# A change to a kernel

A Trainium2 kernel in Tile. Each change is traced through the code before it is run; then its result is given, and at the end why.

## The inputs

From the reference program:

~~~python
D_MODEL = 1024
BATCH = 1
SEQ = 256
DEPTH = 1
HG_HEADS = 8
HG_DK = 128
HG_DV = 128
HG_WIDTH = HG_HEADS * HG_DK
HG_VWIDTH = HG_HEADS * HG_DV
HG_CHUNK = 64
NORM_EPS = 1e-5
RW_HEAD = 64
RW_HEADS = D_MODEL // RW_HEAD
RW_WIDTH = RW_HEADS * RW_HEAD
DECAY_LORA = 64
AAA_LORA = 64
MV_LORA = 32
GATE_LORA = 128
RW_LN_EPS = 64e-5
RW_SPLITS = (RW_WIDTH, RW_WIDTH, RW_WIDTH, DECAY_LORA, DECAY_LORA, AAA_LORA, GATE_LORA)
RW_COLS = 3 * RW_WIDTH + 2 * DECAY_LORA + AAA_LORA + GATE_LORA
IN_SPLITS = (HG_WIDTH, HG_WIDTH, HG_WIDTH, HG_VWIDTH, HG_VWIDTH, RW_COLS, D_MODEL, D_MODEL)
IN_COLS = 3 * HG_WIDTH + 2 * HG_VWIDTH + RW_COLS + 2 * D_MODEL
N_EXPERTS = 32
TOP_K = 4
D_EXPERT = D_MODEL
SWIGLU_ALPHA = 1.702
SWIGLU_LIMIT = 7.0
MOE_BLOCK = 256
DN_ALPHA = (2 * DEPTH) ** 0.25
DN_BETA = (8 * DEPTH) ** -0.25
kernel_name = 'hgrn2_rwkv7_gated_moe_deepnorm_encoder'
~~~

The reference program's inputs, by name, type and shape:

~~~text
x: float32 [1, 256, 1024]
w_in: float32 [1, 1024, 10560]
hg_lb_logits: float32 [1, 1024]
hg_norm_w: float32 [1, 128]
rw_mu: float32 [1, 3392]
rw_w0: float32 [1, 2, 1024]
rw_w_up: float32 [1, 2, 64, 1024]
rw_a0: float32 [1, 1024]
rw_a_up: float32 [1, 64, 1024]
rw_g_up: float32 [1, 128, 1024]
rw_k_k: float32 [1, 1024]
rw_k_a: float32 [1, 1024]
rw_r_k: float32 [1, 16, 64]
rw_lnx_w: float32 [1, 1024]
rw_lnx_b: float32 [1, 1024]
rw_v_down: float32 [0, 1024, 32]
rw_v_up: float32 [0, 32, 1024]
rw_v0: float32 [0, 1024]
proj_a: float32 [1, 1024, 1024]
proj_b: float32 [1, 1024, 1024]
w_out: float32 [1, 1024, 1024]
ln1_g: float32 [1, 1024]
ln1_b: float32 [1, 1024]
router_w: float32 [1, 1024, 32]
router_b: float32 [1, 32]
moe_w1: float32 [1, 32, 1024, 2048]
moe_b1: float32 [1, 32, 2048]
moe_w2: float32 [1, 32, 1024, 1024]
moe_b2: float32 [1, 32, 1024]
ln2_g: float32 [1, 1024]
ln2_b: float32 [1, 1024]
~~~

## The kernel

This version passes the check below. Parts that the changes do not touch are left out, as marked.

~~~python
import math
from contextlib import ExitStack
import concourse.bass as bass
import concourse.tile as tile
from concourse import mybir
from concourse._compat import with_exitstack
F32 = mybir.dt.float32
F32R = mybir.dt.float32r
BF16 = mybir.dt.bfloat16
I32 = mybir.dt.int32
AF = mybir.ActivationFunctionType
OP = mybir.AluOpType
PSUM = bass.MemoryType.PSUM
P = 128
S = 256
D = 1024
KT = 8
KAPPA = math.exp(-0.5)
ALPHA = 2.0 ** 0.25
NE = 32
C_HQ, C_FF, C_FB, C_HI, C_OG = 0, 1024, 2048, 3072, 4096
C_RW = 5120
C_LORA = C_RW + 3072
C_GA, C_GB = 8512, 9536
STEPS = 8
QUARTER = 90.0
NW = 3
RB = 3
LA = 3
NG = 4
def rb(h):
    return 64 * (1 - h)
def qb(h, d):
    return rb(h) + (32 if d == 0 else 0)
def qk(h, d):
    return rb(h) + (0 if d == 0 else 32)
@with_exitstack
def tile_encoder(ctx: ExitStack, tc: tile.TileContext, A, out):
    nc = tc.nc
    V, SC, G, T = nc.vector, nc.scalar, nc.gpsimd, nc.tensor
    const = ctx.enter_context(tc.tile_pool(name="const", bufs=1))
    jp = const.tile([P, P], I32, name="jp")
    G.iota(jp, pattern=[[1, P]], base=0, channel_multiplier=-1)
    ident = const.tile([P, P], F32, name="ident")
    V.tensor_scalar(ident, jp, 0.0, None, op0=OP.is_equal)
    tri = const.tile([P, P], F32, name="tri")
    V.tensor_scalar(tri, jp, 0.0, None, op0=OP.is_gt)
    ones = const.tile([P, P], F32, name="ones")
    V.memset(ones, 1.0)
    w_in = A["w_in"][0]
    def rsqrt(pool, src, n, scale, eps, floor=False):
        s = pool.tile([P, n], F32, name="nw_s")
        if floor:
            V.tensor_scalar(s, src, eps, None, op0=OP.max)
        else:
            V.tensor_scalar(s, src, scale, eps, op0=OP.mult, op1=OP.add)
        y = pool.tile([P, n], F32, name="nw_y")
        t = pool.tile([P, n], F32, name="nw_t")
        V.tensor_scalar(y.bitcast(I32), s.bitcast(I32), 1, None, op0=OP.logical_shift_right)
# ... lines 60 to 66 left out
    ps = front.enter_context(tc.tile_pool(name="ps", bufs=3, space=PSUM))
    fc = front.enter_context(tc.tile_pool(name="fc", bufs=1))
    def bank(tag, bufs=None):
        return ps.tile([P, 512], F32, name="bank_" + tag, tag=tag, bufs=bufs)
    bd, bs, bc, bh, by = (lambda t=t, n=n: bank(t, n) for t, n in (("d", 3), ("p", 1), ("c", 2), ("h", 1), ("y", 1)))
    def cp(eng, out, in_):
        if eng is SC:
            SC.activation(out, in_, AF.Copy)
        else:
            eng.tensor_copy(out, in_)
    late = ctx.enter_context(tc.tile_pool(name="late", bufs=1, side="right"))
    X = late.tile([P, KT, S], F32, name="xT0", tag="r", bufs=4)
    obT = late.tile([P, KT, S], F32, name="obT", tag="r", bufs=4)
    oaT = late.tile([P, KT, S], F32, name="oaT", tag="r", bufs=4)
    ring = front.enter_context(tc.tile_pool(name="ring", bufs=3))
    def split(hi, lo, src, eng):
        SC.activation(hi, src, AF.Copy)
        eng.tensor_tensor(out=lo, in0=src, in1=hi.bitcast(F32), op=OP.subtract)
    hlp = [None]
    recent = [None]
    def run_all(gen):
        try:
            while True:
                next(gen)
        except StopIteration as s:
            return s.value
    def dense(*args, **kw):
        return run_all(dense_parts(*args, **kw))
    def dense_parts(w, c0, mov, tok=False, tiles=(0, 1)):
# ... lines 96 to 98 left out
        for kh in range(2):
            wt = ring.tile([P, 4, 256], F32, name="wt")
            recent[0] = nc.sync.dma_start(out=wt, in_=w[512 * kh:512 * kh + 512, c0:c0 + 256].rearrange("(k p) n -> p k n", p=P))
            for kq in range(2):
                wq = wt[:, 2 * kq:2 * kq + 2, :]
                if pair:
                    wh = hlp[0].tile([P, 2, 256], F32R, name="wh")
                    wl = hlp[0].tile([P, 2, 256], F32R, name="wl")
# ... lines 107 to 121 left out
    ld = tc.alloc_tile_pool(name="ld", bufs=1)
    x_tok = ld.tile([P, 2, D], F32, name="x_tok")
# ... lines 124 to 126 left out
    prm = ld.tile([P, P], F32, name="prm")
# ... lines 128 to 145 left out
    for k in range(0, KT, 2):
        b = bd()
        for kk in range(2):
            for t in range(2):
                T.transpose(out=b[:, kk * 256 + t * P:kk * 256 + (t + 1) * P],
                            in_=x_tok[:, t, (k + kk) * P:(k + kk + 1) * P], identity=ident)
        cp((V, SC)[k // 2 % 2], X[:, k:k + 2, :], b.rearrange("p (k s) -> p k s", k=2))
    nrow = n
    b = bs()
    T.transpose(out=b[:, :nrow], in_=prm[:nrow, :], identity=ident[:nrow, :nrow])
    pv = fc.tile([P, nrow], F32, name="pv")
    V.tensor_copy(pv, b[:, :nrow])
    hm = fc.tile([P, nrow], F32, name="hm")
    V.tensor_scalar(hm, pv, 0.5, None, op0=OP.mult)
    om = fc.tile([P, nrow], F32, name="om")
# ... lines 161 to 163 left out
    id64 = fc.tile([P, 64], F32, name="id64")
    V.tensor_tensor(out=id64, in0=ident[:, 0:64], in1=ident[:, 64:128], op=OP.add)
    blk = fc.tile([P, P], F32, name="blk")
    V.memset(blk, 0.0)
    V.memset(blk[0:64, 0:64], 1.0)
    V.memset(blk[64:128, 64:128], 1.0)
    jm = ld.tile([P, 32], F32, name="jm")
# ... lines 171 to 173 left out
    smask = fc.tile([P, 2, 64], F32, name="smask")
# ... lines 175 to 178 left out
    umask = fc.tile([P, 4], I32, name="umask")
# ... lines 180 to 183 left out
    half = fc.tile([P, 2], F32, name="half")
    m16 = fc.tile([P, 32], F32, name="m16")
    V.memset(m16, 0.0)
    pi = fc.tile([P, 1], I32, name="pi")
    G.iota(pi, pattern=[[0, 1]], base=0, channel_multiplier=1)
    V.tensor_scalar(pi, pi, 16, None, op0=OP.bitwise_and)
# ... lines 190 to 195 left out
    reset = fc.tile([P, S], F32, name="reset")
    V.memset(reset, 1.0)
    V.memset(reset[:, 0:S:32], 0.0)
    ii = ld.tile([P, 2, 32], I32, name="ii")
    G.iota(ii[:, 0, :], pattern=[[0, 32]], base=0, channel_multiplier=1)
    G.iota(ii[:, 1, :], pattern=[[1, 32]], base=0, channel_multiplier=0)
    xo = ld.tile([P, 32], I32, name="xo")
    V.tensor_tensor(out=xo, in0=ii[:, 0, :], in1=ii[:, 1, :], op=OP.bitwise_xor)
    V.tensor_scalar(xo, xo, 31, None, op0=OP.bitwise_and)
    lmask = fc.tile([P, 6, 32], I32, name="lmask")
    V.tensor_scalar(lmask[:, 0, :], xo, 0, None, op0=OP.is_equal)
    xs = ld.tile([P, 32], I32, name="xs")
    for l in range(5):
        V.tensor_scalar(xs, xo, l, None, op0=OP.logical_shift_right)
        V.tensor_scalar(lmask[:, l + 1, :], xs, 1, None, op0=OP.is_equal)
    gb1 = late.tile([P, 16], F32, name="gb1")
    V.tensor_copy(gb1, pv[:, row["g1"]:row["g1"] + 16])
    rwt = late.tile([P, KT, NE], F32, name="rwt")
    nc.scalar.dma_start(out=rwt, in_=A["router_w"][0].rearrange("(k p) e -> p k e", p=P))
    rbt = late.tile([P, NE], F32, name="rbt")
    rsrc = A["router_b"][0]
    nc.scalar.dma_start(out=rbt, in_=bass.AP(tensor=rsrc.tensor, offset=rsrc.offset, ap=[[0, P], [1, NE]]))
    def col(t, name, j=0):
        return t[:, row[name] + j:row[name] + j + 1]
    hl = pv[:, row["hl"]:row["hl"] + 8]
    sm = fc.tile([P, 4, 8], F32, name="sm")
    V.tensor_tensor(out=sm[:, 0], in0=hl, in1=hl, op=OP.subtract)
    SC.activation(sm[:, 1], sm[:, 0], AF.Exp)
    V.reciprocal(sm[:, 0], sm[:, 1])
    V.tensor_tensor(out=sm[:, 2], in0=sm[:, 0], in1=sm[:, 1], op=OP.mult)
    lbt = fc.tile([P, 2, 8], F32, name="lbt")
    V.tensor_tensor(out=lbt[:, 0], in0=sm[:, 2], in1=sm[:, 2], op=OP.subtract)
    V.tensor_scalar(lbt[:, 1], lbt[:, 0], -0.5, 0.5, op0=OP.mult, op1=OP.add)
    V.tensor_tensor(out=lbt[:, 0], in0=lbt[:, 0], in1=lbt[:, 1], op=OP.add)
    ld.release()
    bias = late.tile([P, 4, 768], BF16, name="bias")
    sel = late.tile([P, 32], BF16, name="sel")
    V.tensor_tensor(out=sel, in0=ident[:, 0:32], in1=ident[:, 64:96], op=OP.add)
    V.tensor_tensor(out=sel, in0=sel, in1=ident[:, 96:128], op=OP.add)
    def split_biases(tmp, g):
        bg = bias[:, g]
        fg = tmp.tile([P, 2, STEPS, 2, 32], F32, name="BK").rearrange("p d i s t -> p (d i s t)")[:, :768]
        for c0, src in ((0, A["moe_b1"][0]), (512, A["moe_b2"][0])):
            n = src.shape[1] // 4
            with tc.issue_after(recent[0].ins):
                nc.scalar.dma_start(out=fg[:, c0:c0 + n], in_=bass.AP(tensor=src.tensor, offset=src.offset + 32 * g * n,
                                                                      ap=[[0, 4], [n, 32], [1, n]]))
        SC.activation(bg, fg, AF.Copy)
        V.tensor_tensor(out=fg, in0=fg, in1=bg, op=OP.subtract)
        SC.activation(bg[64:128], fg[64:128], AF.Copy)
        V.tensor_tensor(out=bg[96:128], in0=fg[96:128], in1=bg[96:128], op=OP.subtract)
    sh = front.enter_context(tc.tile_pool(name="sh", bufs=1))
    pads = [fc.tile([P, S + 2], F32, name=f"pad{i}") for i in range(2)]
# ... lines 249 to 251 left out
    def shift(dst, src, name, j=0, n=P):
        pad = pads[npad[0] % 2]
        npad[0] += 1
        cp(SC, pad[:n, 1:S + 1], src)
        t1 = sh.tile([P, S], F32, name="sh_t")
        SC.activation(t1[:n], src, AF.Copy, scale=col(om, name, j)[:n])
        s = sh.tile([P, S], F32, name="sh_s")
        V.tensor_tensor(out=s[:n], in0=pad[:n, 0:S], in1=pad[:n, 2:S + 2], op=OP.add)
        V.scalar_tensor_tensor(out=dst, in0=s[:n], scalar=col(hm, name, j)[:n], in1=t1[:n],
                               op0=OP.mult, op1=OP.add)
    def sigmoid(dst, src, bias=None):
        SC.activation(dst, src, AF.Tanh, scale=0.5, **({} if bias is None else dict(bias=bias)))
        V.tensor_scalar(dst, dst, 0.5, 0.5, op0=OP.mult, op1=OP.add)
    lora = fc.tile([P, 3, S], F32, name="lora")
    b = lora1
    shift(lora[:, 0, :], b[:, :S], "muw")
    shift(lora[:64, 1, :], b[:64, S:], "mua", n=64)
    SC.activation(lora[:, 0, :], lora[:, 0, :], AF.Tanh)
    b = lora2
    shift(lora[:, 2, :], b[:, S:], "mug")
    sigmoid(lora[:, 2, :], lora[:, 2, :])
    done = set()
    box = {}
    def dense_stream(rw, tmp, hp):
# ... lines 276 to 284 left out
        for t_ in ("A", "B"):
            g = late.tile([P, 2, 512], F32, name="gate2", tag=t_)
# ... lines 287 to 289 left out
        for n, t_ in enumerate(("kt", "k0", "sq", "sg")):
            yield from gate_part(C_GA + 256 * n, [tmp.tile([P, 512], F32, name="gate", tag=t_)])
            split_biases(tmp, n)
        done.add("gates")
    def prepare_stream(rw, tmp):
        for c in range(4):
            yield ("at", c * QUARTER + 15)
            yield ("need", f"run{c - 2}")
            yield ("need", f"k{c}")
            yield from rwkv_prepare(c, rw, tmp)
    def mix_stream(hp):
        for c in range(4):
            yield ("at", c * QUARTER + 50)
            yield ("need", f"in{c}")
            yield from hgrn_mix(c, hp)
            done.add(f"mix{c}")
        hp.release()
        pools["s"] = ctx.enter_context(tc.tile_pool(name="ringS", bufs=1, side="right")), 2
        done.add("ring")
    def run_stream(rw, W):
        for c in range(4):
            yield ("at", c * QUARTER + 70)
            yield ("need", f"inv{c}")
            yield from rwkv_run(c, rw, W)
            done.add(f"run{c}")
# ... lines 315 to 337 left out
    def rwkv_columns(qi, rw, tmp):
        kt = tmp.tile([P, 2, S], F32, name="kt")
        AS = late.tile([P, 2, 2, S], F32, name="AS", tag="A")
        vT = rw.tile([P, 2, S], F32, name="vT")
        box[f"col{qi}"] = kt, AS, vT
        def column(i, dst):
            b = yield from dense_parts(w_in, C_RW + 1024 * i + 256 * qi, X)
            for r in range(2):
                shift(dst[:, r], b[:, r * S:(r + 1) * S], "mu", 8 * i + 2 * qi + r)
            done.add("krv"[(1, 0, 2).index(i)] + str(qi))
        for i in (1, 0, 2):
            yield from column(i, (AS[:, :, 1], kt, vT)[i])
    def rwkv_prepare(qi, rw, tmp):
        kt, AS, vT = box[f"col{qi}"]
        L = [late.tile([P, 2, 16, 64], F32, name="L", tag="l", bufs=4) for _ in range(2)]
        Y = rw.tile([P, 16, 32], F32, name="Y", bufs=2)
        bon = rw.tile([P, 2, S], F32, name="bon", bufs=2)
        BS = rw.tile([P, 2, STEPS - 1, 2, 64], F32, name="BS", bufs=2)
        scl = rw.tile([P, 2, 2, STEPS - 1], F32, name="scl", bufs=2)
        vt = rw.tile([P, 2, 2, P], F32, name="vt", bufs=2)
        box[f"prep{qi}"] = L, Y, vt, bon, BS, scl
        cq = slice(256 * qi, 256 * qi + 256)
        wup = tmp.tile([P, 256], F32, name="wup")
        nc.scalar.dma_start(out=wup, in_=A["rw_w_up"][0].rearrange("a l n -> (a l) n")[:, cq])
        aup = tmp.tile([64, 256], F32, name="aup")
        nc.scalar.dma_start(out=aup, in_=A["rw_a_up"][0][:, cq])
        KB = late.tile([P, 2, 2, S], F32, name="KB", tag="B")
        k0 = tmp.tile([P, 2, S], F32, name="k0")
        sq = tmp.tile([P, 2, S], F32, name="sq")
# ... lines 367 to 378 left out
        for r in range(2):
            for t in range(2):
                for h in range(2):
                    n = 4 * r + 2 * t + h
                    T.matmul(b[64 * h:64 * h + 64, r * S + t * P:r * S + (t + 1) * P],
                             lhsT=rs[:, n:n + 1].to_broadcast([P, 64]), rhs=ident, start=True, stop=True)
        V.tensor_tensor(out=AS[:, :, 0], in0=k0, in1=b.rearrange("p (r s) -> p r s", r=2), op=OP.mult)
        sqb = tmp.tile([P, 2, S], F32, name="sqb", tag="sq")
# ... lines 387 to 389 left out
        for t in range(2):
            for r in range(2):
                T.transpose(out=b[:, (2 * t + r) * P:(2 * t + r + 1) * P], in_=vT[:, r, t * P:(t + 1) * P], identity=ident)
        cp(V, vt.rearrange("p t r c -> p (t r c)"), b)
        yield 1
        def pair(r):
# ... lines 396 to 398 left out
            sg = tmp.tile([P, 2, S], F32, name="sg", tag="sg")
            b = bs()
            for d in range(2):
                T.matmul(b[:, d * S:(d + 1) * S], lhsT=wup[64 * d:64 * d + 64, cj],
                         rhs=lora[64 * d:64 * d + 64, 0, :], start=True, stop=True)
                SC.activation(sg[:, d, :], b[:, d * S:(d + 1) * S], AF.Tanh, scale=0.5,
                              bias=col(hm, "w0", 8 * d + j))
            V.tensor_scalar(sg, sg, 0.5, 0.5, op0=OP.mult, op1=OP.add)
            at = tmp.tile([P, S], F32, name="at")
            b = bs()
            T.matmul(b[:, :S], lhsT=aup[:, cj], rhs=lora[:64, 1, :], start=True, stop=True)
            sigmoid(at, b[:, :S], col(hm, "a0", j))
            yield 1
# ... lines 412 to 422 left out
            ee = late.tile([P, 2048], F32, name="ee", tag="e")
# ... lines 424 to 427 left out
            E = ee[:, 0:1024].rearrange("p (a s) -> p a s", a=4)
            csv = cs.rearrange("p (c t) -> p c t", t=32)
            V.scalar_tensor_tensor(out=E[:, 1:3, :].rearrange("p d (c t) -> p (d c) t", t=32),
                                   in0=csv[:, :, 31:32].to_broadcast([P, 16, 32]), scalar=-0.5, in1=csv,
                                   op0=OP.mult, op1=OP.add)
            V.tensor_tensor(out=E[:, 0:4:3, :], in0=E[:, 1:3, :], in1=sg, op=OP.subtract)
            yield 2
            hc = tmp.tile([P, 2, 7], F32, name="hc")
# ... lines 436 to 438 left out
            sc_ = scl[:, r]
            SC.activation(sc_, hc, AF.Exp, scale=-0.5 * KAPPA)
            EXB = ee[:, 1024:1536].rearrange("p (a s) -> p a s", a=2)
            SC.activation(EXB[:, 0], E[:, 1], AF.Exp, scale=KAPPA)
            SC.activation(EXB[:, 1], E[:, 3], AF.Exp, scale=-KAPPA)
            SC.activation(E[:, 0:2], E[:, 0:2], AF.Exp, scale=-KAPPA)
            SC.activation(E[:, 2:4], E[:, 2:4], AF.Exp, scale=KAPPA)
            yield 2
            BK = tmp.tile([P, 2, STEPS, 2, 32], F32, name="BK")
# ... lines 448 to 481 left out
        def inverse():
            ee = late.tile([P, 2048], F32, name="ee", tag="e")
            Q = ee[:, 0:512].rearrange("p (n t) -> p n t", n=16)
            N = tmp.tile([P, 16, 16], F32, name="N", tag="k0")
            R = tmp.tile([P, 64], F32, name="R")
            RS = tmp.tile([P, 16, 32], F32, name="RS", tag="sg")
            def blocks(ap, q, d):
                v = ap.rearrange("p n (u t) -> p t u n", u=2)
                return v if d == 0 else v[:, ::-1, ::-1, :]
# ... lines 491 to 512 left out
            XB = ee[:, 512:1024].rearrange("p (n t) -> p n t", n=16)
# ... lines 514 to 540 left out
    def rwkv_run(qi, rw, W):
        L, Y, vt, bon, BS, scl = box[f"prep{qi}"]
        gup = rw.tile([P, 256], F32, name="gup")
# ... lines 544 to 549 left out
        def values(i):
            for d in range(2):
                c = 7 - i if d else i
                for h in range(2):
                    cp(SC, W[qk(h, d):qk(h, d) + 32, i % NW, :, 2 * h + d, :],
                       vt[32 * (c % 4):32 * (c % 4) + 32, c // 4, :, 64 * h:64 * h + 64])
        def outputs(i):
            for r in range(2):
                for h in range(2):
                    for d in range(2):
                        c = 7 - i if d else i
                        T.matmul(yv[32 * (c % 4):32 * (c % 4) + 32, c // 4, r, h, :], lhsT=L[h][:, d, 8 * r + i, 32:64],
                                 rhs=W[:, i % NW, r, 2 * h + d, :], start=c % 4 not in begun, stop=i >= 6 and r + h == 2)
                        begun.add(c % 4)
        def step_operand(i):
            Zi = rw.tile([P, 2, 2, 2, 64], F32, name="Z", bufs=3)
            b = bc()
            bv = b[:, :256].rearrange("p (r c) -> p r c", r=2)
            for r in range(2):
                T.transpose(out=bv[:, r, :], in_=BS[:, r, i].rearrange("p d t -> p (d t)"), identity=ident)
            for h in range(2):
                hs = slice(64 * h, 64 * h + 64)
                for r in range(2):
                    if r:
                        for d in range(2):
                            SC.activation(Zi[hs, r, h, d], id64[hs], AF.Copy, scale=scl[hs, r, d, i:i + 1])
                    else:
                        G.tensor_tensor(out=Zi[hs, r, h], in0=id64[hs].unsqueeze(1).to_broadcast([64, 2, 64]),
# ... lines 578 to 581 left out
        def chain():
# ... lines 583 to 588 left out
            for i in range(STEPS):
# ... lines 590 to 593 left out
                yield 0.7
                g_ps = bc()
                for r in range(2):
                    for h in range(2):
# ... lines 598 to 601 left out
                g = rw.tile([P, 2, 64], F32, name="gs")
                cp(V, g, g_ps[:, 0:128].rearrange("p (r v) -> p r v", r=2))
                yield 0.7
                u_ps = bc()
                for r in range(2):
                    for h in range(2):
# ... lines 608 to 615 left out
                if i == STEPS - 1:
                    outputs(i)
                    break
                b = bc()
                s_ps = b[:, 0:256].rearrange("p (r d v) -> p r d v", r=2, d=2)
                for r in range(2):
# ... lines 622 to 630 left out
        def finish():
            st = rw.tile([P, 8, 6], F32, name="gn_st")
            mv = rw.tile([P, 8, 2], F32, name="gn_mv")
# ... lines 634 to 636 left out
            for n in range(8):
                V.bn_aggr(mv[:, n, :], st[:, n, :])
            yield 1
            rs = rsqrt(rw, mv[:, :, 1], 8, 1.0, 64e-5)
            yn = rw.tile([P, 4, P], F32, name="yn", tag="Z", bufs=3)
            ynv = yn.rearrange("p a (h v) -> p (a h) v", h=2)
            for n in range(8):
                V.tensor_scalar(ynv[:, n, :], yg[:, n, :], mv[:, n, 0:1], rs[:, n:n + 1],
                                op0=OP.subtract, op1=OP.mult)
            yield 2
            b = bc()
            for r in range(2):
                for t in range(2):
                    T.transpose(out=b[:, r * S + t * P:r * S + (t + 1) * P], in_=yn[:, 2 * t + r, :], identity=ident)
            b2 = bc()
            for r in range(2):
                j = 2 * qi + r
                T.matmul(b2[:, r * S:(r + 1) * S], lhsT=gup[:, r * P:(r + 1) * P], rhs=lora[:, 2, :],
                         start=True, stop=True)
                V.scalar_tensor_tensor(out=bon[:, r], in0=b[:, r * S:(r + 1) * S], scalar=col(pv, "lw", j),
# ... lines 657 to 662 left out
    def hgrn_in(g, hp):
        N2 = 2 * S
        q = hp.tile([P, N2], F32, name="hq", tag="hq")
        FT = hp.tile([P, 2, N2], F32, name="FT")
        b = yield from dense_parts(w_in, C_HQ + 256 * g, X)
        cp(V, q, b)
        for d, c in ((1, C_FF), (0, C_FB)):
            b = yield from dense_parts(w_in, c + 256 * g, X)
            SC.activation(FT[:, d], b, AF.Tanh, scale=0.5)
            for hh in range(2):
                f = FT[:, d, hh * S:(hh + 1) * S]
                jj = 2 * g + hh
                SC.activation(f, f, AF.Identity, scale=lbt[:, 1, jj:jj + 1], bias=lbt[:, 0, jj:jj + 1])
        done.add(f"f{g}")
        vt = hp.tile([P, 2, 256], F32, name="hv")
        og = hp.tile([P, N2], F32, name="og")
# ... lines 679 to 682 left out
        b = yield from dense_parts(w_in, C_OG + 256 * g, X)
        SC.activation(og, b, AF.Tanh, scale=0.5)
        V.scalar_tensor_tensor(out=og, in0=og, scalar=1.0, in1=b, op0=OP.add, op1=OP.mult)
        done.add(f"og{g}")
    def hgrn_mix(g, hp):
        N2 = 2 * S
        q, FT, vt, og = box[f"in{g}"]
        QQ = hp.tile([P, 2, N2], F32, name="QQ")
        KK = hp.tile([P, 2, N2], F32, name="KK")
        V.tensor_tensor(out=QQ, in0=FT, in1=q.unsqueeze(1).to_broadcast([P, 2, N2]), op=OP.mult)
        V.tensor_scalar(KK[:, ::-1, :], FT, -1.0, 1.0, op0=OP.mult, op1=OP.add)
        As = hp.tile([P, 4, 32], F32, name="As")
        Am = hp.tile([P, 2, 2, S], F32, name="Am")
        def pick(tt, h):
            base = tt[:, 0, :]
            return bass.AP(tensor=base.tensor, offset=base.offset,
                           ap=[base.ap[0], [2 * h, N2 // (2 * h)], [N2 + h, 2], [1, h]])
        def tpick(tt, nb, h, off, st):
            base = tt[:, 0, :]
            return bass.AP(tensor=base.tensor, offset=base.offset + off,
                           ap=[base.ap[0], [2, N2 // (2 * h)], [st, 2], [0, h]])
        def sub(ap, tok, n, h):
            nb = max(1, n // (2 * h))
            b0 = tok // (2 * h)
            return ap[:, b0:b0 + nb]
        b = bh()
        bv = b[:, :128].rearrange("p (a t) -> p a t", a=4)
# ... lines 710 to 717 left out
        yield 1
        nb = N2
        for l in range(8):
            h = 1 << l
            qa, ka = pick(QQ, h), pick(KK, h)
            if l < 5:
                KS = hp.tile([P, N2], F32, name="KS", tag="hq")
# ... lines 725 to 754 left out
            elif l == 6:
                b = bh()
                bv = b[:, :256].rearrange("p (a s t) -> p a s t", a=2, s=2)
                for hh in range(2):
                    for sh_ in range(2):
                        for sd in range(2):
                            s0 = hh * S + P * sh_ + 64 * sd
                            t0 = hh * S + P * sh_ + 64 * (1 - sd)
                            T.matmul(bv[64 * sd:64 * sd + 64, hh, sh_, :], lhsT=KK[:, sd, s0:s0 + 64],
                                     rhs=QQ[:, 1 - sd, t0:t0 + 64], start=True, stop=True)
                for sd in range(2):
                    r0 = slice(64 * sd, 64 * sd + 64)
                    for sh_ in range(2):
                        c0 = P * sh_ + 64 * (1 - sd)
                        cp(V, Am[r0, sh_, :, c0:c0 + 64], bv[r0, :, sh_, :])
            else:
# ... lines 771 to 779 left out
            if l < 7:
                st = (FT[:, 1, 0:1].offset - FT[:, 0, 0:1].offset)
                (V, V, G)[l % 3].tensor_tensor(out=qa, in0=qa, in1=tpick(FT, nb, h, 1, st - 1), op=OP.mult)
                V.tensor_tensor(out=ka, in0=ka, in1=tpick(FT, nb, h, st + 1, -st - 1), op=OP.mult)
                if l < 6:
                    nb //= 2
                    (V, G)[l % 2].tensor_tensor(out=FT[:, :, :nb], in0=FT[:, :, 0:2 * nb:2], in1=FT[:, :, 1:2 * nb:2],
                                    op=OP.mult)
            yield 2.5
        yield ("need", f"og{g}")
        b = bh()
        ov = b.rearrange("p (a c) -> p a c", c=P)
        for hh in range(2):
            for tt in range(2):
                for t in range(2):
                    T.matmul(ov[:, 2 * hh + tt, :], lhsT=Am[:, t, hh, tt * P:(tt + 1) * P],
                             rhs=vt[:, t, hh * P:(hh + 1) * P], start=t == 0, stop=t == 1)
        ms = hp.tile([P, 4], F32, name="hms")
        on = hp.tile([P, 4, P], F32, name="hon", tag="hq")
        for a in range(4):
            SC.activation(on[:, a, :], ov[:, a, :], AF.Square, accum_out=ms[:, a:a + 1])
        yield 2
        rs = rsqrt(hp, ms, 4, 1.0 / P, 1e-5)
        for a in range(4):
            V.tensor_scalar(on[:, a, :], ov[:, a, :], rs[:, a:a + 1], None, op0=OP.mult)
        yield 2
        b = bh()
        for a in range(4):
            T.transpose(out=b[:, a * P:(a + 1) * P], in_=on[:, a, :], identity=ident)
        for hh in range(2):
            V.scalar_tensor_tensor(out=oaT[:, 2 * g + hh, :], in0=b[:, hh * S:(hh + 1) * S], scalar=col(hm, "hn"),
                                   in1=og[:, hh * S:(hh + 1) * S], op0=OP.mult, op1=OP.mult)
    tmp = tc.alloc_tile_pool(name="tmp", bufs=1)
    hp = tc.alloc_tile_pool(name="hp", bufs=1, side="right")
    gates = []
    def gate_part(w, tiles):
        for n, g in enumerate(tiles):
            b = yield from dense_parts(w_in, w + 256 * n, X)
            fetch()
            SC.activation(g, b, AF.Tanh, scale=0.5)
            gates.append(g)
    NA, NBB = 4, RB
    w1d, w2d = A["moe_w1"][0], A["moe_w2"][0]
    order = "llssellpprrrppqqrbbb"
    pools = dict(r=(late, 4), l=(late, 4), e=(late, 1))
    turn = [0]
    def slot(shape):
        key = order[turn[0] % len(order)]
        turn[0] += 1
        pool, n_ = pools[key]
        return pool.tile(shape, F32, name="ring_" + key, tag=key, bufs=n_)
    def at(src, e):
        return src[e] if isinstance(e, int) else src[bass.ds(e, 1)].squeeze(0)
    def load(e, n):
        if n < KT:
            t = slot([P, 2 * D])
            nc.sync.dma_start(out=t, in_=at(w1d, e)[n * P:(n + 1) * P, :])
        else:
            t = slot([P, 2, D])
            k = 2 * (n - KT)
            nc.sync.dma_start(out=t, in_=at(w2d, e)[k * P:(k + 2) * P, :].rearrange("(k p) n -> p k n", p=P))
        return t
    ahead = []
    seq = [(0, n) for n in range(KT)]
    for e in range(NE):
        nxt = [(e + 1, n) for n in range(KT) if e < NE - 1]
        seq += nxt[:LA] + [(e, n) for n in range(KT, 12)] + nxt[LA:]
    steps = [0]
    def fetch(n=None):
        if n is None:
            n = (2, 1, 2, 2, 0)[steps[0]] if steps[0] < 5 else 1
            steps[0] += 1
        for _ in range(n):
            i = len(ahead)
            if i >= order.index("b"):
                return
            k = order[i]
            m = order[:i].count(k)
            want = dict(l="run2" if m < 2 else "run3", s="ring", e="e", p="runs" if m < NA - 2 else "m", q="m",
                        r=("gates", "gates", "ob", "oa")[m % 4])[k]
            if want not in done:
                return
            with tc.issue_after(recent[0].ins):
                ahead.append(load(*seq[i]))
    with tc.tile_pool(name="rw", bufs=1) as rw:
        W = rw.tile([P, NW, 2, 4, 64], F32, name="W")
        for h in range(2):
            for d in range(2):
                G.memset(W[qb(h, d):qb(h, d) + 32, :, :, 2 * h + d, :], 0.0)
        interleave([(dense_stream(rw, tmp, hp), 1.2), (prepare_stream(rw, tmp), 0.6),
                    (mix_stream(hp), 1.3), (run_stream(rw, W), 2)])
    done.add("runs")
    ringA = ctx.enter_context(tc.tile_pool(name="ringA", bufs=1, side="right"))
    pools.update(p=(ringA, NA), q=(ringA, 2))
    def deviations(pool, st):
        mv = pool.tile([P, 2, 2], F32, name="ln_mv")
        for t in range(2):
            V.bn_aggr(mv[:, t, :], st[:, t].rearrange("p a b -> p (a b)"))
        sd = rsqrt(pool, mv[:, :, 1], 2, 1.0, 1e-5)
        nb = pool.tile([P, 2], F32, name="ln_nb")
        V.scalar_tensor_tensor(out=nb, in0=mv[:, :, 0], scalar=-1.0, in1=sd, op0=OP.mult, op1=OP.mult)
        return mv, sd, nb
    lg = late.tile([P, 2, NE + 4], F32, name="lg")
    V.memset(lg[:, :, NE:], -3.0e38)
    radd = late.tile([P, 2, NE], F32, name="radd")
    b = by()
    for k in range(KT):
        T.matmul(b[:, NE:2 * NE], lhsT=gb1[:, 8 + k:9 + k].to_broadcast([P, P]), rhs=rwt[:, k, :],
                 start=k == 0, stop=False)
    V.tensor_tensor(out=rwt, in0=rwt, in1=gb1[:, 0:8].unsqueeze(2).to_broadcast([P, KT, NE]), op=OP.mult)
    for k in range(KT):
        T.matmul(b[:, 0:NE], lhsT=ones, rhs=rwt[:, k, :], start=False, stop=k == KT - 1)
    V.tensor_copy(radd.rearrange("p a e -> p (a e)"), b[:, :2 * NE])
    V.tensor_tensor(out=radd[:, 1], in0=radd[:, 1], in1=rbt, op=OP.add)
    with tc.tile_pool(name="mg", bufs=1) as mg, tc.tile_pool(name="hlp", bufs=4) as hlp[0]:
        obh, obl = (ringA.tile([P, KT, S], F32R, name=n_, tag="q", bufs=2) for n_ in ("obh", "obl"))
        oah, oal = (ringA.tile([P, KT, S], F32R, name=n_, tag="p", bufs=NA) for n_ in ("oah", "oal"))
        for which, (hi, lo, o, wp) in enumerate(((obh, obl, obT, A["proj_b"][0]),
                                                 (oah, oal, oaT, A["proj_a"][0]))):
            for g in range(4):
                js = slice(2 * g, 2 * g + 2)
                split(hi[:, js], lo[:, js], o[:, js], V)
            done.add("oa" if which else "ob")
            if which:
                mh, ml = (ringA.tile([P, KT, S], F32R, name=n_, tag="q", bufs=2) for n_ in ("mh", "ml"))
            for g in range(4):
                b = dense(wp, 256 * g, (hi, lo))
                fetch()
                gt = gates[4 * which + g]
                V.scalar_tensor_tensor(out=gt, in0=gt, scalar=1.0, in1=b, op0=OP.add, op1=OP.mult)
                if which:
                    js = slice(2 * g, 2 * g + 2)
                    V.tensor_tensor(out=gt, in0=gt, in1=gates[g], op=OP.add)
                    gv = gt.rearrange("p (k s) -> p k s", k=2)
                    SC.activation(mh[:, js], gv, AF.Copy, scale=0.5)
                    V.scalar_tensor_tensor(out=ml[:, js], in0=gv, scalar=0.5, in1=mh[:, js].bitcast(F32),
                                           op0=OP.mult, op1=OP.subtract)
        st = mg.tile([P, 2, 4, 6], F32, name="ln_st")
        logits = by()
        x1 = [late.tile([P, D], F32, name="x1", tag=t_) for t_ in ("A", "B")]
        for t in range(2):
            nc.scalar.dma_start(out=x1[t], in_=xsrc[:, t, :])
        for g in range(4):
            b = dense(A["w_out"][0], 256 * g, (mh, ml), tok=True)
            fetch()
            c = slice(256 * g, 256 * g + 256)
            for t in range(2):
                V.scalar_tensor_tensor(out=x1[t][:, c], in0=x1[t][:, c], scalar=ALPHA,
                                       in1=b[:, 256 * t:256 * t + 256], op0=OP.mult, op1=OP.add)
                V.bn_stats(st[:, t, g, :], x1[t][:, c])
            b = bh()
            for k in range(2):
                for t in range(2):
                    T.transpose(out=b[:, k * 256 + t * P:k * 256 + (t + 1) * P],
                                in_=x1[t][:, g * 256 + k * P:g * 256 + (k + 1) * P], identity=ident)
            xT = tmp.tile([P, 2, S], F32, name="xT", tag=("kt", "k0")[g % 2])
            SC.activation(xT.rearrange("p k s -> p (k s)"), b, AF.Copy)
            for k in range(2):
                for t in range(2):
                    T.matmul(logits[:, t * NE:(t + 1) * NE], lhsT=xT[:, k, t * P:(t + 1) * P], rhs=rwt[:, 2 * g + k, :],
                             start=g + k + t == 0, stop=g + k + t == 5)
        done.add("m")
        fetch(20)
        mv, sd, nb = deviations(mg, st)
        for t in range(2):
            V.scalar_tensor_tensor(out=lg[:, t, :NE], in0=radd[:, 0], scalar=nb[:, t:t + 1], in1=radd[:, 1],
                                   op0=OP.mult, op1=OP.add)
            V.scalar_tensor_tensor(out=lg[:, t, :NE], in0=logits[:, t * NE:(t + 1) * NE], scalar=sd[:, t:t + 1],
                                   in1=lg[:, t, :NE], op0=OP.mult, op1=OP.add)
        SC.activation(x1[1], x1[1], AF.Identity, scale=sd[:, 1:2], bias=nb[:, 1:2])
        V.tensor_scalar(x1[0], x1[0], mv[:, 0, 0:1], sd[:, 0:1], op0=OP.subtract, op1=OP.mult)
    tmp.release()
    front.close()
    mo = ctx.enter_context(tc.tile_pool(name="mo", bufs=1))
    m2 = ctx.enter_context(tc.tile_pool(name="m2", bufs=2))
    pools["b"] = (ctx.enter_context(tc.tile_pool(name="ringB", bufs=1)), NBB)
    ps_acc = ctx.enter_context(tc.tile_pool(name="ps_acc", bufs=1, space=PSUM))
    ps_w = ctx.enter_context(tc.tile_pool(name="ps_w", bufs=1, space=PSUM))
    def tpb():
        return ps_w.tile([P, 512], F32, name="tpb")
    def ypb():
        return ps_w.tile([P, 512], F32, name="ypb")
    def hpb():
        return ps_w.tile([P, 512], F32, name="hpb", bufs=2)
    def four():
        return [[ps_acc.tile([P, 512], F32, name=f"acc{t}{j}") for j in range(2)] for t in range(2)]
    gbr = mo.tile([32, P], F32, name="gbr")
    for i, name in enumerate(("ln1_g", "ln1_b", "ln2_g", "ln2_b")):
        nc.scalar.dma_start(out=gbr[8 * i:8 * i + 8, :], in_=A[name][0].rearrange("(q n) -> q n", n=P))
    io64 = mo.tile([P, 64], F32, name="io64")
    G.iota(io64, pattern=[[1, 64]], base=1, channel_multiplier=0, allow_small_or_imprecise_dtypes=True)
    top = mo.tile([P, 2, 8], F32, name="top")
    mk = mo.tile([P, 2, NE], F32, name="mk")
    gate = mo.tile([P, 2, NE], F32, name="gate")
    posm = mo.tile([P, 2, NE], F32, name="posm")
    ngm = mo.tile([P, 2], F32, name="ngm")
    gs = mo.tile([P, 2], F32, name="gsum")
    rep = mo.tile([P, 2, NE + 4], F32, name="rep")
    for t in range(2):
        V.max(out=top[:, t, :], in_=lg[:, t, :NE])
    V.memset(top[:, :, 4:8], -3.0e38)
    for t in range(2):
        V.match_replace(out=rep[:, t, :], in_to_replace=top[:, t, :], in_values=lg[:, t, :], imm_value=3.0e38)
    V.tensor_tensor(out=mk, in0=rep[:, :, :NE], in1=lg[:, :, :NE], op=OP.not_equal)
    b = tpb()
    T.matmul(b[:, 0:NE], lhsT=tri, rhs=mk[:, 0, :], start=True, stop=True)
    T.matmul(b[:, NE:2 * NE], lhsT=tri, rhs=mk[:, 1, :], start=True, stop=False)
    T.matmul(b[:, NE:2 * NE], lhsT=ones, rhs=mk[:, 0, :], start=False, stop=True)
    V.scalar_tensor_tensor(out=posm, in0=b[:, :2 * NE].rearrange("p (t e) -> p t e", t=2), scalar=1.0, in1=mk,
                           op0=OP.add, op1=OP.mult)
    V.tensor_scalar(ngm, top[:, :, 0], -1.0, None, op0=OP.mult)
    for t in range(2):
        SC.activation(gate[:, t, :], lg[:, t, :NE], AF.Exp, bias=ngm[:, t:t + 1])
    V.tensor_tensor(out=gate, in0=gate, in1=mk, op=OP.mult)
    V.tensor_reduce(gs, gate, axis=mybir.AxisListType.X, op=OP.add)
    V.reciprocal(gs, gs)
    V.tensor_tensor(out=gate, in0=gate, in1=gs.unsqueeze(2).to_broadcast([P, 2, NE]), op=OP.mult)
    def spread(o, i, c):
        for q in range(4):
            r = 8 * i + 4 * c + q
            T.matmul(o[:, q * P:(q + 1) * P], lhsT=ident[:32, r:r + 1].to_broadcast([32, P]), rhs=gbr,
                     start=q == 0, stop=q == 3)
    batches = [list(range(0, 2))] + [list(range(e, min(e + NG, NE))) for e in range(2, NE, NG)]
    GAIN = 14
    def slots_of(es):
        oh = m2.tile([P, 2, NG, 64], F32, name="oh", bufs=1)
        n = len(es)
        V.tensor_tensor(out=oh[:, :, :n], in0=io64.unsqueeze(1).unsqueeze(1).to_broadcast([P, 2, n, 64]),
                        in1=posm[:, :, es[0]:es[0] + n].unsqueeze(3).to_broadcast([P, 2, n, 64]), op=OP.is_equal)
        return oh
    def gated(oh, es):
        ohg = m2.tile([P, 2, NG, 64], F32, name="ohg", bufs=1)
        n = len(es)
        G.tensor_tensor(out=ohg[:, :, :n], in0=oh[:, :, :n],
                        in1=gate[:, :, es[0]:es[0] + n].unsqueeze(3).to_broadcast([P, 2, n, 64]), op=OP.mult)
        return ohg
    def pick_tokens(oh, ne, bare):
        xg = m2.tile([P, KT, NG, 64], F32, name="xg")
        def part(k):
            b = tpb()
            bv = b.rearrange("p (k e s) -> p k e s", k=2, s=64)
            for kk in range(2):
                n = k + kk
                for t in range(2):
                    T.matmul(b[:, kk * 256:kk * 256 + ne * 64], lhsT=x1[t][:, n * P:(n + 1) * P],
                             rhs=oh[:, t, :ne].rearrange("p e s -> p (e s)"), start=t == 0, stop=t == 1)
            for kk in range(2):
                n = k + kk
                if bare:
                    SC.activation(xg[:, n, :ne], bv[:, kk, :ne], AF.Identity, scale=gb1[:, n:n + 1], bias=gb1[:, 8 + n:9 + n])
                else:
                    SC.activation(xg[:, n, :ne], bv[:, kk, :ne], AF.Copy)
        return xg, [lambda k=k: part(k) for k in range(0, KT, 2)]
    def places(ohg, ei):
        ot = m2.tile([P, S], F32R, name="ot")
        sg = m2.tile([P, 1], F32, name="slotg")
        b = tpb()
        for t in range(2):
            for j in range(2):
                T.matmul(b[64 * j:64 * j + 64, t * P:(t + 1) * P], lhsT=ohg[:, t, ei, :], rhs=ident,
                         start=True, stop=True)
        SC.activation(b[:, :S], b[:, :S], AF.Copy, accum_out=sg)
        V.tensor_scalar(ot, b[:, :S], 0.0, None, op0=OP.is_gt)
        return ot, sg
    class Expert:
        def __init__(self, xg, ei, ws, bias1, bias2):
            self.xg, self.ei, self.bias1, self.bias2 = xg, ei, bias1, bias2
            self.w1 = ws[:KT]
            self.w2 = [ws[KT + k // 2][:, k % 2] for k in range(KT)]
        def first(self, ks):
            if ks[0] == 0:
                self.hbs = [hpb(), hpb()]
                self.bias1(self.hbs)
            for k in ks:
                for cc in range(2):
                    for j in range(2):
                        c0 = j * 1024 + cc * 512
                        T.matmul(self.hbs[cc][64 * j:64 * j + 64, :], lhsT=self.xg[:, k, self.ei, :],
                                 rhs=self.w1[k][:, c0:c0 + 512], start=False, stop=k == KT - 1)
        def places(self, ohg):
            self.ot, self.sg = places(ohg, self.ei)
        def activate(self):
            self.act = act = m2.tile([P, 512], F32, name="act", bufs=1)
            glu = [m2.tile([P, 256], F32, name="glu") for _ in range(2)]
            sgm = [m2.tile([P, 256], F32, name="sgm") for _ in range(2)]
            lin = [act[:, cc * 256:cc * 256 + 256] for cc in range(2)]
            for cc in range(2):
                V.tensor_scalar(glu[cc], self.hbs[cc][:, 0:512:2], 7.0, None, op0=OP.min)
                V.tensor_scalar(lin[cc], self.hbs[cc][:, 1:512:2], 7.0, -7.0, op0=OP.min, op1=OP.max)
                SC.activation(sgm[cc], glu[cc], AF.Sigmoid, scale=1.702)
            for cc in range(2):
                V.scalar_tensor_tensor(out=lin[cc], in0=lin[cc], scalar=1.0, in1=glu[cc], op0=OP.add, op1=OP.mult)
                V.tensor_tensor(out=lin[cc], in0=lin[cc], in1=sgm[cc], op=OP.mult)
        def transpose(self):
            self.aT = m2.tile([P, 4, P], F32, name="aT", bufs=1)
            b = tpb()
            for c in range(4):
                T.transpose(out=b[:, c * P:(c + 1) * P], in_=self.act[:, c * P:(c + 1) * P], identity=ident)
            SC.activation(self.aT.rearrange("p c s -> p (c s)"), b, AF.Copy)
        def second(self):
            yb = ypb()
            self.bias2(yb)
            for k, j in ([(k, j) for k in range(6) for j in range(2)] + [(k, j) for j in range(2) for k in (6, 7)]):
                T.matmul(yb[64 * j:64 * j + 64, :], lhsT=self.aT[:, k % 4, 64 * (k // 4):64 * (k // 4) + 64],
                         rhs=self.w2[k][:, j * 512:(j + 1) * 512], start=False, stop=k == KT - 1)
            yh = m2.tile([P, 512], F32R, name="yh", bufs=1)
            yl = m2.tile([P, 512], F32R, name="yl", bufs=1)
            SC.activation(yh, yb, AF.Copy, scale=self.sg)
            V.scalar_tensor_tensor(out=yl, in0=yb, scalar=self.sg, in1=yh.bitcast(F32), op0=OP.mult, op1=OP.subtract)
            self.y = yh, yl
        def scatter(self, acc, first, last):
            for n, y in enumerate(self.y):
                for t in range(2):
                    for j in range(2):
                        T.matmul(acc[t][j], lhsT=self.ot[64 * j:64 * j + 64, t * P:(t + 1) * P],
                                 rhs=y[64 * j:64 * j + 64, :], start=first and n == 0, stop=last and n == 1)
    def bias_parts(e):
        bt, r = bias[:, e // 8], 4 * (e % 8)
        def pick(q):
            return sel[:, r + q:r + q + 1].to_broadcast([P, 64])
        def bias1(hbs):
            for cc in range(2):
                for j in range(2):
                    T.matmul(hbs[cc][64 * j:64 * j + 64, :], lhsT=pick(2 * j + cc), rhs=bt[:, 0:512], start=True, stop=False)
        def bias2(yb):
            for c in range(2):
                for j in range(2):
                    T.matmul(yb[64 * j:64 * j + 64, c * 256:(c + 1) * 256], lhsT=pick(2 * j + c), rhs=bt[:, 512:768],
                             start=c == 0, stop=False)
        return bias1, bias2
    def bias_rows(e):
        def pick(q):
            return ident[0:4, q:q + 1].to_broadcast([4, 64])
        def bias1(hbs):
            b1r = m2.tile([4, 512], F32, name="b1r", tag="aT", bufs=1)
            nc.scalar.dma_start(out=b1r, in_=at(A["moe_b1"][0], e).rearrange("(q n) -> q n", q=4))
            for cc in range(2):
                for j in range(2):
                    T.matmul(hbs[cc][64 * j:64 * j + 64, :], lhsT=pick(2 * j + cc), rhs=b1r, start=True, stop=False)
        def bias2(yb):
            b2r = m2.tile([4, 256], F32, name="b2r", tag="glu")
            nc.scalar.dma_start(out=b2r, in_=at(A["moe_b2"][0], e).rearrange("(q n) -> q n", q=4))
            for c in range(2):
                for j in range(2):
                    T.matmul(yb[64 * j:64 * j + 64, c * 256:(c + 1) * 256], lhsT=pick(2 * j + c), rhs=b2r,
                             start=c == 0, stop=False)
        return bias1, bias2
    acc = four()
    aid = mo.tile([P, P], F32, name="aid")
    fin = mo.tile([P, 2, D], F32, name="fin", tag="fin")
    def gains2():
        for i in range(2):
            for c in range(2):
                b = tpb()
                spread(b, 2 + i, c)
                SC.activation(fin[:, i, c * 512:(c + 1) * 512], b, AF.Copy)
    cnt = mo.tile([P, 1], F32, name="cnt")
    cnti = mo.tile([P, 1], I32, name="cnti")
    def weights(e):
        while seq.index((e, 11)) >= len(ahead):
            ahead.append(load(*seq[len(ahead)]))
        return [ahead[seq.index((e, n))] for n in range(12)]
    def begin(e):
        b = batches[which[e]]
        return Expert(picked[which[e]][0], e - b[0], weights(e), *bias_parts(e))
    def counts():
        b = tpb()
        for t in range(2):
            T.matmul(b[:, :NE], lhsT=ones, rhs=mk[:, t, :], start=t == 0, stop=t == 1)
        V.tensor_reduce(cnt, b[:, :NE], axis=mybir.AxisListType.X, op=OP.max)
        V.tensor_copy(cnti, cnt)
    def residual():
        V.tensor_scalar(aid, ident, ALPHA, None, op0=OP.mult)
        for i, op in ((0, OP.mult), (1, OP.add)):
            for c in range(2):
                b = tpb()
                spread(b, i, c)
                for t in range(2):
                    xs = x1[t][:, c * 512:(c + 1) * 512]
                    V.tensor_tensor(out=xs, in0=xs, in1=b, op=op)
        for t in range(2):
            for j in range(2):
                T.matmul(acc[t][j], lhsT=aid, rhs=x1[t][:, j * 512:(j + 1) * 512], start=False, stop=False)
    which = {e: n for n, b in enumerate(batches) for e in b}
    with tc.manual_schedule(engines={mybir.EngineType.PE, mybir.EngineType.DVE, mybir.EngineType.Activation}):
# ... lines 1165 to 1210 left out
    with tc.If(most > 64):
# ... lines 1212 to 1214 left out
        for blk_ in range(1, S // 64):
            with tc.For_i(0, NE, 1) as e:
                pc = m2.tile([P, 2, 2], F32, name="pc")
                oh = m2.tile([P, 2, NG, 64], F32, name="oh", bufs=1)
                ohg = m2.tile([P, 2, NG, 64], F32, name="ohg", bufs=1)
# ... lines 1220 to 1243 left out
    st = mo.tile([P, 2, 2, 6], F32, name="ln_st2")
# ... lines 1245 to 1248 left out
    mv = mo.tile([P, 2, 2], F32, name="ln_mv2")
    for t in range(2):
        V.bn_aggr(mv[:, t, :], st[:, t].rearrange("p a b -> p (a b)"))
    nm = mo.tile([P, 2], F32, name="ln_nm")
    V.tensor_scalar(nm, mv[:, :, 0], -1.0, None, op0=OP.mult)
    f = [[x1[t][:, c * 512:(c + 1) * 512] for c in range(2)] for t in range(2)]
    cols = [slice(c * 512, c * 512 + 512) for c in range(2)]
    for c in range(2):
        SC.activation(f[1][c], acc[1][c], AF.Identity, bias=nm[:, 1:2])
        G.tensor_tensor(out=f[1][c], in0=f[1][c], in1=fin[:, 0, cols[c]], op=OP.mult)
    sd = rsqrt(mo, mv[:, :, 1], 2, 1.0, 1e-5)
    for c in range(2):
        V.scalar_tensor_tensor(out=f[0][c], in0=acc[0][c], scalar=nm[:, 0:1], in1=fin[:, 0, cols[c]],
                               op0=OP.add, op1=OP.mult)
    for t in range(2):
        for c in range(2):
            V.scalar_tensor_tensor(out=f[t][c], in0=f[t][c], scalar=sd[:, t:t + 1], in1=fin[:, 1, cols[c]],
                                   op0=OP.mult, op1=OP.add)
            (nc.sync, nc.scalar)[t].dma_start(out=osrc[:, t, cols[c]], in_=f[t][c])
_INS = ['x', 'w_in', 'hg_lb_logits', 'hg_norm_w', 'rw_mu', 'rw_w0', 'rw_w_up', 'rw_a0', 'rw_a_up', 'rw_g_up',
        'rw_k_k', 'rw_k_a', 'rw_r_k', 'rw_lnx_w', 'rw_lnx_b', 'proj_a', 'proj_b', 'w_out', 'ln1_g', 'ln1_b',
        'router_w', 'router_b', 'moe_w1', 'moe_b1', 'moe_w2', 'moe_b2', 'ln2_g', 'ln2_b']
def kernel(**inputs):
# ... lines 1272 to 1276 left out
    for name in _INS:
        a = _np.ascontiguousarray(inputs[name])
        arrays[f"in_{name}_dram"] = a
        aps[name] = nc.dram_tensor(f"in_{name}_dram", a.shape, mybir.dt.from_np(a.dtype), kind="ExternalInput").ap()
    out = nc.dram_tensor("out_0_dram", (1, S, D), F32, kind="ExternalOutput").ap()
# ... lines 1282 to 1286 left out
~~~

## The check

Each version is built for the chip and then run in the instruction-level simulator with its race detector on. The run must end, and the outputs must be finite and agree with the reference within bounds. A version can fail by a data race, a semaphore race, a deadlock, NaN or inf, wrong values, a read of memory that it has not written, or a refusal by the build. The simulator fills memory that was never written with NaN and refuses most reads of bytes that still belong to an earlier tile. Tile gives a tile its slot at its first write; tiles of one tag take their slots in the order in which the code first writes them, while other ready work may be reordered; a deadlock over slots is found when the kernel is built.

## Change 1, to the kernel above

~~~diff
--- before.py
+++ after.py
@@ -938,6 +938,9 @@
                 for t in range(2):
                     T.matmul(logits[:, t * NE:(t + 1) * NE], lhsT=xT[:, k, t * P:(t + 1) * P], rhs=rwt[:, 2 * g + k, :],
                              start=g + k + t == 0, stop=g + k + t == 5)
+        b = bc()
+        for n in range(5):
+            T.matmul(b.rearrange("p (a s) -> p a s", a=2), lhsT=ident, rhs=lora[:, 0:3:2], start=True, stop=True)
         done.add("m")
         fetch(20)
         mv, sd, nb = deviations(mg, st)
@@ -946,8 +949,8 @@
                                    op0=OP.mult, op1=OP.add)
             V.scalar_tensor_tensor(out=lg[:, t, :NE], in0=logits[:, t * NE:(t + 1) * NE], scalar=sd[:, t:t + 1],
                                    in1=lg[:, t, :NE], op0=OP.mult, op1=OP.add)
-        SC.activation(x1[1], x1[1], AF.Identity, scale=sd[:, 1:2], bias=nb[:, 1:2])
-        V.tensor_scalar(x1[0], x1[0], mv[:, 0, 0:1], sd[:, 0:1], op0=OP.subtract, op1=OP.mult)
+        for t in range(2):
+            SC.activation(x1[t], x1[t], AF.Identity, scale=sd[:, t:t + 1], bias=nb[:, t:t + 1])
     tmp.release()
     front.close()
     mo = ctx.enter_context(tc.tile_pool(name="mo", bufs=1))
~~~

### Trace

1. The diff, hunk by hunk.
   - Hunk 1, after the `w_out` loop and before `done.add("m")`: takes `b = bc()` (PSUM tag "c", 2 bufs, [128, 512] F32, one bank). It issues five matmuls with `lhsT=ident` and `rhs=lora[:, 0:3:2]`, all `start=True, stop=True`, all into the same 512 columns. Nothing reads `b` afterwards.
   - Hunk 2: `x1[0]` was normalised by `V.tensor_scalar` with `mv`, `sd`; now both `x1[0]` and `x1[1]` go through `SC.activation(... AF.Identity, scale=sd, bias=nb)`. No new tile.

2. Shapes of the matmul. `lora` is `fc.tile([P, 3, S])`, so `lora[:, 0:3:2]` picks indices 0 and 2: [128, 2, 256], strides 512 and 1 elements. That is 512 moving columns, at the limit of 512. The output `b.rearrange("p (a s) -> p a s", a=2)` is [128, 2, 256], contiguous, 2048 bytes, one bank. `ident` is [128, 128] F32, giving K=128 and M=128. Both operands are F32 in SBUF, as in the existing `rhs=lora[:, 2, :]` with F32 `gup`. The operands are legal.

3. Was every byte of `lora` that is read ever written? `shift(lora[:, 0, :], b[:, :S], "muw")` has n=P, so 128 partitions by 256 columns of index 0 are written, followed by the Tanh. `shift(lora[:, 2, :], b[:, S:], "mug")` fills index 2 in full, followed by `sigmoid`. Only index 1 is partial: `lora[:64, 1, :]`. Would the stride touch index 1? The slice 0:3:2 yields 0 and 2 only, so the unwritten half of index 1 is skipped.

4. Is `lora` still alive? It belongs to `fc`, entered on `front`, and `front.close()` follows `tmp.release()`, after the hunk. Tag "lora" has a single tile. `fc` is not reused earlier, so the read finds its own bytes.

5. Does `bc()` get a slot? Tag "c" has 2 bufs. Its printed earlier users are `step_operand`, `g_ps`, `u_ps`, `s_ps` and `finish`, all in the run stream that ends inside `interleave`. The first new matmul waits for the older holder's releases. Those readers, such as `cp(V, g, g_ps...)`, do not depend on the new matmul, and the streams end before the `mg` block. Could `dense_parts` use "c" as well? Its bank choice is left out, but a user of it would be released by its epilogue in program order, also before the matmul. No cycle follows.

6. The tile is never read. Its accessors are five TensorE writes; the release depends on these. Successive writes from one full-array tile go in program order on TensorE, and MATMULs start and complete in order by the Trainium skill's tensor-engine page. Each `start=True` overwrites, so the values stay finite and unused. When `front.close()` frees the pool, `ps_acc` and `ps_w` take the banks later; Tile adds the release dependency on the last matmul.

7. Does the new group disturb `logits`? `logits = by()` is tag "y", one bank of its own; tag "c" is different. A `start` clears bits only in its own 2 KiB bank. The logits group's last matmul at g=3, k=1, t=1 gives 5, `stop`. It is in another bank. Nothing is cleared.

8. The python name `b` is rebound. After the hunk, `b` is next used at `b = tpb()`. No printed line between reads the old one: `deviations` uses `mv`, `sd`, `nb`. The rebinding is harmless.

9. Activation of `x1[0]`. Earlier value: (x − mean)·sd. New value: x·sd + nb with `nb` = (mean · −1) · sd, from `V.scalar_tensor_tensor(out=nb, in0=mv[:, :, 0], scalar=-1.0, in1=sd, ...)`. The two are equal up to fp32 rounding. `nb[:, 0:1]` is written for both columns, since `nb` is [P, 2]. Index t=0 pairs with the t=0 statistics. `x1[1]` already took this path.

10. Ordering in place. `x1[0]` is read by the `T.transpose` calls and `V.bn_stats` before; Tile tracks that WAR on ScalarE as it did for `x1[1]`. Later readers, `pick_tokens` and `residual`, depend on the ScalarE write. Is `mv` now unused outside? `deviations` still reads it for `sd` and `nb`, so it stays live. The logits path uses raw `x1` through `xT`, unaffected by rounding here, so routing is unchanged.

11. Does `manual_schedule` matter? It opens later, and both edits lie before it. The extra PE work can delay other work, such as the later `tpb` matmuls.

12. Weighing. The riskiest new access is the read of `lora[:, 0:3:2]`, closed by the two full-width `shift` writes of indices 0 and 2. Next is the slot of tag "c", closed by the run stream ending earlier. The five matmuls look like a warming stretch whose result is discarded. The remaining doubt is an unread PSUM tile or left-out bank use. The forecast is a pass.

Verdict before the run: it passes the check (chance of passing: 94 in 100).

### Result

The version passed the check. It also gave the right result on a Trainium2 chip.

## Why change 1 passed

A near version read memory that it had not written, or went out of bounds:

~~~text
RuntimeError: Attempt to read data for sbuf tensor lora_252 (id: 44) accessed memory that's partially uninitialized
~~~

From that version to this one:

~~~diff
--- before.py
+++ after.py
@@ -941,5 +941,5 @@
         b = bc()
         for n in range(5):
-            T.matmul(b, lhsT=ident, rhs=lora[:, 0:2].rearrange("p a s -> p (a s)"), start=True, stop=True)
+            T.matmul(b.rearrange("p (a s) -> p a s", a=2), lhsT=ident, rhs=lora[:, 0:3:2], start=True, stop=True)
         done.add("m")
         fetch(20)
~~~

It could most easily have broken at the operand of the five added matmuls, since `lora` is only partly written. The tile is `fc.tile([P, 3, S])`. Index 0 is filled on all 128 partitions by `shift(lora[:, 0, :], b[:, :S], "muw")`, and index 2 by `shift(lora[:, 2, :], b[:, S:], "mug")`. Index 1 gets only its lower half: `shift(lora[:64, 1, :], b[:64, S:], "mua", n=64)`, so no printed line writes partitions 64 to 127 of index 1.

The near version read `lora[:, 0:2]`, which is indices 0 and 1 on 128 partitions, and its run stopped with `sbuf tensor lora_252` and "partially uninitialized". The only printed difference is the operand pair. `lora[:, 0:3:2]` takes indices 0 and 2, both complete, still 512 columns; the output is viewed as [128, 2, 256] to match. The rule, from the check and the message, is that every byte a plain matmul reads must have been written, even when its result is discarded.

The other hunk is an algebraic rewrite: `nb` is minus mean times `sd`, so scale and bias give the same normalised `x1[0]` up to rounding.

The trace in hindsight. Step 3 decided it: it listed the writers of each index of `lora` and found that the stride skips the half-written one, which the near version's message confirms as the real risk. Step 5 rested partly on left-out lines, since `dense_parts` and parts of `chain` may take banks unseen; the pass settles that the slot of tag "c" was obtained in this build. Step 9's equality follows from the printed `nb` line. The doubt over the unread PSUM tile is settled too, as the build and the run accepted it.

To carry over. When a dummy or warming matmul borrows an existing tile as operand, list which partitions of each slice were written, because in a tile with one half-height slice a full-height read is safe only for the slices that are complete.
